# A change to a kernel

A Trainium2 kernel in Tile. Each change is traced through the code before it is run; then its result is given, and at the end why.

## The inputs

From the reference program:

~~~python
D_MODEL = 1024
BATCH = 1
SEQ = 2048
DEPTH = 1
ATTN_HEADS = 8
ATTN_KV_HEADS = 2
HEAD_DIM = 64
ATTN_GROUP = ATTN_HEADS // ATTN_KV_HEADS
ATTN_WIDTH = ATTN_HEADS * HEAD_DIM
KV_WIDTH = ATTN_KV_HEADS * HEAD_DIM
ROT_DIM = HEAD_DIM // 4
ROPE_THETA = 500000.0
IDX_HEADS = 4
IDX_DIM = 64
TOPK_MAX = 256
Q_BLOCK = 128
SSM_HEADS = 16
SSM_HEAD_DIM = 64
SSM_WIDTH = SSM_HEADS * SSM_HEAD_DIM
SSM_GROUPS = 4
SSM_HEADS_PER_GROUP = SSM_HEADS // SSM_GROUPS
SSM_STATE = 64
CONV_K = 4
CHUNK = 128
CONV_WIDTH = SSM_WIDTH + 2 * SSM_GROUPS * SSM_STATE
N_BRANCH = 2
EPS = 1e-6
SPLIT_SIZES = (ATTN_WIDTH, KV_WIDTH, KV_WIDTH, ATTN_WIDTH,
               IDX_HEADS * IDX_DIM, IDX_DIM, IDX_HEADS,
               SSM_WIDTH, SSM_WIDTH, SSM_GROUPS * SSM_STATE, SSM_GROUPS * SSM_STATE, SSM_HEADS,
               N_BRANCH * D_MODEL)
IN_WIDTH = sum(SPLIT_SIZES)
SPLIT_OFFSETS = tuple(int(o) for o in np.cumsum(SPLIT_SIZES)[:-1])
_drawn_inputs = setup_inputs
def setup_inputs(seed: int = 0) -> dict:
    key = jax.random.key(seed)
    ks = jax.random.split(key, 16)
    f32 = jnp.float32
    x = jax.random.normal(ks[0], (BATCH, SEQ, D_MODEL), f32)
    offset = jax.random.randint(ks[1], (BATCH, 1), 0, 4096, dtype=jnp.int32)
    positions = jnp.arange(SEQ, dtype=jnp.int32)[None, :] + offset
    norm_w = 1.0 + 0.02 * jax.random.normal(ks[2], (DEPTH, D_MODEL), f32)
    w_in = jax.random.normal(ks[3], (DEPTH, D_MODEL, IN_WIDTH), f32) * D_MODEL ** -0.5
    gate_bias = 0.01 * jax.random.normal(ks[4], (DEPTH, N_BRANCH * D_MODEL), f32)
    conv_w = jax.random.normal(ks[5], (DEPTH, CONV_K, CONV_WIDTH), f32) * CONV_K ** -0.5
    conv_b = 0.01 * jax.random.normal(ks[6], (DEPTH, CONV_WIDTH), f32)
    u = jax.random.uniform(ks[7], (DEPTH, SSM_HEADS), f32)
    dt0 = jnp.exp(u * (jnp.log(0.1) - jnp.log(0.001)) + jnp.log(0.001))
    dt_bias = dt0 + jnp.log(-jnp.expm1(-dt0))
    a_log = jnp.log(jax.random.uniform(ks[8], (DEPTH, SSM_HEADS), f32, 1.0, 16.0))
    d_skip = 1.0 + 0.1 * jax.random.normal(ks[9], (DEPTH, SSM_HEADS), f32)
    ssm_norm_w = 1.0 + 0.02 * jax.random.normal(ks[10], (DEPTH, SSM_WIDTH), f32)
    w_branch_a = jax.random.normal(ks[11], (DEPTH, ATTN_WIDTH, D_MODEL), f32) * ATTN_WIDTH ** -0.5
    w_branch_b = jax.random.normal(ks[12], (DEPTH, SSM_WIDTH, D_MODEL), f32) * SSM_WIDTH ** -0.5
    w_out = jax.random.normal(ks[13], (DEPTH, D_MODEL, D_MODEL), f32) * D_MODEL ** -0.5
    final_norm_w = 1.0 + 0.02 * jax.random.normal(ks[14], (D_MODEL,), f32)
    return {"x": x, "positions": positions, "norm_w": norm_w, "w_in": w_in, "gate_bias": gate_bias,
            "conv_w": conv_w, "conv_b": conv_b, "dt_bias": dt_bias, "a_log": a_log, "d_skip": d_skip,
            "ssm_norm_w": ssm_norm_w, "w_branch_a": w_branch_a, "w_branch_b": w_branch_b,
            "w_out": w_out, "final_norm_w": final_norm_w}
def setup_inputs(seed=0):
    import zlib
    import numpy as np
    out = dict(_drawn_inputs(seed))
    spreads = {}
    factors = {'norm_w': 3.604,
     'gate_bias': 27.472,
     'conv_b': 26.036,
     'ssm_norm_w': 94.564,
     'final_norm_w': 23.659,
     'd_skip': 27.241}
    for name, (base, spread) in spreads.items():
        noise = np.random.default_rng([zlib.crc32(name.encode()), seed]).standard_normal(out[name].shape)
        drawn = base * np.exp(spread * noise) if base else spread * noise
        out[name] = __import__('jax').numpy.asarray(drawn.astype(out[name].dtype))
    for name, factor in factors.items():
        out[name] = (out[name] * factor).astype(out[name].dtype)
    return out
~~~

## The kernel

This version passes the check below. Parts that the changes do not touch are left out, as marked.

~~~python
import math
from contextlib import ExitStack
import numpy as _np
import concourse.bass as bass
import concourse.tile as tile
from concourse import mybir
from concourse.masks import make_identity
FT = mybir.dt.float32
F16 = mybir.dt.float16
BF = mybir.dt.bfloat16
I32 = mybir.dt.int32
U8 = mybir.dt.uint8
I8 = mybir.dt.int8
AF = mybir.ActivationFunctionType
OP = mybir.AluOpType
AX = mybir.AxisListType
PSUM = bass.MemoryType.PSUM
DRAM = bass.MemoryType.DRAM
P = 128
S = 2048
D = 1024
NT = S // P
KC = D // P
H = 8
G = 2
HD = 64
IH = 4
NH = 16
# ... lines 29 to 32 left out
C_ZB, C_XB, C_BB, C_CB, C_DT, C_GT = 1604, 2628, 3652, 3908, 4164, 4180
TINY = 2.0 ** -126
BIG = 3.0e38
def MARK(label):
    pass
def _chain(*gens):
    for g in gens:
        yield from g
def _run_all(gen):
    while True:
        try:
            next(gen)
        except StopIteration as e:
            return e.value
def _take(gen, n):
    for _ in range(n):
# ... lines 49 to 62 left out
def _zip(a, b, na, nb):
    ia = ib = 0
    la = lb = True
    while la or lb:
        if la and (not lb or ia * nb <= ib * na):
            try:
                w = next(a)
                ia += 1
                yield w
            except StopIteration:
                la = False
        elif lb:
            try:
                w = next(b)
                ib += 1
                yield w
            except StopIteration:
                lb = False
def interleave(main, sides):
    total = max(1e-9, main[1])
    done, pos = 0.0, [0.0] * len(sides)
    for w in main[0]:
        done += w
        for k, (gen, ln) in enumerate(sides):
            while pos[k] is not None and pos[k] < ln * done / total:
                try:
                    pos[k] += next(gen)
                except StopIteration:
                    pos[k] = None
    for k, (gen, ln) in enumerate(sides):
        if pos[k] is not None:
            for _ in gen:
                pass
# ... lines 96 to 104 left out
XG = (0,), (1,), (2, 3)
SQE = "AVAA"
SPE = "PAAA"
TRE = "VA", "VA", "VA", "VA"
GB0 = 0
ORD = 'x0', 'p', 'b', 'x1', 'x2', 'x3', 'x'
# ... lines 111 to 131 stand in the diff
T_CNT = 4.5
F_FIN = 1.0
def hybrid_block(ctx, tc, a, out, dbg=None):
    nc = tc.nc
    V, A, PL, PE, SP = nc.vector, nc.scalar, nc.gpsimd, nc.tensor, nc.sync
    def pool(name, bufs, **kw):
        return ctx.enter_context(tc.tile_pool(name=name, bufs=bufs, **kw))
    x_d = a["x"][0]
    w_d = a["w_in"][0]
    cst = pool("cst", 1)
    dram = pool("dram", 1, space=DRAM)
    sm = pool("sm", 4)
    xctx = ExitStack()
    xp = xctx.enter_context(tc.tile_pool(name="xp", bufs=1))
    wpA = xctx.enter_context(tc.tile_pool(name="wpA", bufs=1))
    sctx = ExitStack()
    wsA = sctx.enter_context(tc.tile_pool(name="wsA", bufs=1))
    xsctx = ExitStack()
    xs = xsctx.enter_context(tc.tile_pool(name="xs", bufs=1))
    psc = ExitStack()
    psA = psc.enter_context(tc.tile_pool(name="psA", bufs=3, space=PSUM))
    psT = psc.enter_context(tc.tile_pool(name="psT", bufs=3, space=PSUM))
    psL = psc.enter_context(tc.tile_pool(name="psL", bufs=2, space=PSUM))
    def accps(shape, dt=FT):
        return psA.tile(shape, dt, name="acc", tag="acc")
    def trps(shape, dt=FT):
        return psT.tile(shape, dt, name="trp", tag="trp")
    def lgps0(shape, dt=FT):
        return psL.tile(shape, dt, name="lgp", tag="lgp")
    lgps = lgps0
    used = []
    wsc = cst.tile([P, 2 * 32], I32, name="wsc")
    wns = cst.tile([P, 32, KC], FT, name="wns")
# ... lines 165 to 183 left out
        for _ in range(3):
# ... lines 185 to 188 left out
    def weights_g(src, n, kc, name, stage, wp, wtag, junk=None):
# ... lines 190 to 198 left out
        ac = sm.tile([P, 1], FT, name=name + "a", tag="wac")
        A.activation(lo if junk is None else junk[0], st, AF.Square, accum_out=ac)
# ... lines 201 to 205 left out
        PE.matmul(pf, mxn, ac, start=True, stop=True)
# ... lines 207 to 246 left out
    id16 = cst.tile([P, P], F16, name="id16")
# ... lines 248 to 254 left out
    PL.affine_select(triu, triu, pattern=[[1, P]], compare_op=OP.is_ge, fill=0.0, base=0, channel_multiplier=-1)
# ... lines 256 to 267 left out
    mxs = mx[:, 1:2]
# ... lines 269 to 287 left out
        for _ in range(4):
# ... lines 289 to 301 left out
    def xstart():
# ... lines 303 to 305 left out
        def sq(k, o):
# ... lines 307 to 357 left out
        A.activation(th, xt, AF.Square, accum_out=ss)
        V.tensor_scalar(ss, ss, 2.0 ** -20 / D, EPS * 2.0 ** -20, OP.mult, OP.add)
        rs = rsqrt(ss, 1, "xr", p0)
        A.activation(th, xt, AF.Copy, scale=rs)
# ... lines 362 to 365 left out
    def proj(ps, i, hi, lo, first=True, last=True):
# ... lines 367 to 394 left out
    def dt_steps(b, pd):
# ... lines 396 to 413 left out
        A.activation(e, e, AF.Exp, scale=-1.0)
# ... lines 415 to 429 left out
        PE.matmul(pc, triu, fl(da), start=True, stop=True)
        V.tensor_copy(fl(acm[:, bs]), pc)
        pt_ = trps([P, N])
        PE.matmul(pt_, ones, fl(da), start=True, stop=True)
# ... lines 434 to 437 left out
        pv = pt_.rearrange("p (i j r) -> p i j r", j=NH // 2, r=2)
# ... lines 439 to 459 left out
    def conv(ps, m, cws, mi, cp, dst):
# ... lines 461 to 464 left out
        ac = cp.tile([P, 512], FT, name="cac", tag="cac")
# ... lines 466 to 471 left out
    def projT(ps, b, hi, lo, m, t0=0, t1=512):
# ... lines 473 to 490 left out
    X = {0}
    def load_i(c0, n, key, wp, tag, ws):
        MARK("ssdW")
        hi, lo, _, _ = yield from weights_g(w_d[:, c0:c0 + n], n, KC, key, ws, wp, tag)
        W[key] = hi, lo
    def load_dt(ws, wp):
        MARK("dt")
        hi, lo, _, inv = yield from weights_g(w_d[:, C_DT:C_DT + NH], NH, KC, "dt", ws, wp, "wd")
# ... lines 499 to 575 left out
        for hf in range(2):
# ... lines 577 to 579 left out
    def scan(u):
# ... lines 581 to 588 left out
        hs = slice(4 * g, 4 * g + 4)
# ... lines 590 to 639 left out
        def tail():
# ... lines 641 to 645 left out
            for k in range(4):
                MARK("ssdT")
                hl = sp.tile([P, 2, 256], F16, name="ohl")
# ... lines 649 to 682 left out
        while key not in W:
# ... lines 684 to 688 left out
    def idx_tiles(i0, i1, p1):
        for i in range(i0, i1):
# ... lines 691 to 698 left out
            hl = p1.tile([P, 6, 2, HD], F16, name="hl")
# ... lines 700 to 715 left out
    for k, _ in enumerate(xstart()):
# ... lines 717 to 719 left out
    if True:
        ra_ = dict(reuse_waits="tile")
        actx, cctx, ectx = ExitStack(), ExitStack(), ExitStack()
        sp = actx.enter_context(tc.tile_pool(name="sp", bufs=2, **ra_))
        xzp = actx.enter_context(tc.tile_pool(name="xzp", bufs=2, **ra_))
        bcp = actx.enter_context(tc.tile_pool(name="bcp", bufs=2, **ra_))
        cp = cctx.enter_context(tc.tile_pool(name="cp", bufs=2, **ra_))
        p0b = ectx.enter_context(tc.tile_pool(name="p0b", bufs=1, **ra_))
        pd = ectx.enter_context(tc.tile_pool(name="pd", bufs=1, **ra_))
        if True:
# ... lines 730 to 739 left out
            for u in range(-1, 15):
                tm = 20.6 if u % 2 == 0 else 30.8
                sides = []
                if u == -1:
                    sides.append((load_dt(pd, pd), 25))
                else:
                    while ("dt", u // 2 % 4) not in W:
                        next(xst, None)
                    sides.append((scan(u), 11))
                while (u + 1) // 2 % 4 not in X:
                    next(xst, None)
                if u == 9:
                    rope_tables(p0b.tile([P, D], FT, name="xt"))
                if u == 5:
                    wst[0] = _chain(load_bc(1, wsA), load_x(2, wsA), load_z(2, wsA), load_x(3, wsA), load_z(3, wsA))
                    next(wst[0], None)
                if u in (-1, 0, 6, 7, 8):
                    sides.append((_pace(wst[0], tm), tm))
                if u < 6:
                    sides.append((_pace(xst, tm), tm))
                if u == 14:
                    wst[0] = _chain(load_i(C_QI, 256, "iq", wpB, "w2", wsA), load_i(C_QI + 256, NI - 256, "ik", wpA, "w1", wsA))
                    sides.append((_pace(wst[0], tm), tm))
                    gz = projs(15)
                    interleave((_take(gz, 2), 10.2), sides)
# ... lines 765 to 767 left out
                    p1 = actx.enter_context(tc.tile_pool(name="p1a", bufs=2, **ra_))
                    interleave((_chain(gz, idx_tiles(0, NE, p1)), 10.4 + 3.4 * NE), [(scan_last(), SC15)])
                else:
                    interleave((gz if u == -1 else projs(u + 1), tm), sides)
        actx.close()
    psc.close()
    psA = psc.enter_context(tc.tile_pool(name="psA1", bufs=PA_, space=PSUM, reuse_waits="tile"))
    psT = psc.enter_context(tc.tile_pool(name="psT1", bufs=8 - PA_, space=PSUM, reuse_waits="tile"))
# ... lines 776 to 786 stand in the diff
    kk = kx.tile([P, 2, S], F16, name="kk")
    jkS = [kx.tile([P, KC, 256], I8, name="jkS")]
    for i in range(NE):
        load_k(i)
    MARK("topk")
    junkp = kx
    jkV = junkp.tile([P, S], U8, name="jkV")
    jkA = jkS[0].rearrange("p k n -> p (k n)")
    msk = dram.tile([NT, P, S], BF, name="msk")
    tie = junkp.tile([P, S], FT, name="tie")
    PL.iota(tie, pattern=[[1, S]], base=1, channel_multiplier=0, allow_small_or_imprecise_dtypes=True)
    V.tensor_scalar(tie, tie, -TINY, None, OP.mult)
# ... lines 799 to 812 stand in the diff
    cneg = cst.tile([P, 1], FT, name="cneg")
    V.memset(cneg, -(2.0 ** 60))
    nsel = cst.tile([P, NT], FT, name="nsel")
    V.memset(nsel, 0.0)
    bad = cst.tile([P, 1], I32, name="bad")
    qts = {}
    def load_q(i, lp):
        if i not in qts:
            qts[i] = lp.tile([P, IH, P], F16, name="qs", tag="qs")
            SP.dma_start_transpose(qts[i], hix[i, :, 0:IH * P])
        return qts[i]
    def scores(i, sc, lp, s1):
# ... lines 825 to 828 left out
        for c0 in range(0, n, 512):
            c1 = min(n, c0 + 512)
            for h in range(IH):
                ps = lgps([P, 512])
                PE.matmul(ps[:, :c1 - c0], qt[:, h], kk[:, 0, c0:c1], start=True, stop=False)
                PE.matmul(ps[:, :c1 - c0], qt[:, h], kk[:, 1, c0:c1], start=False, stop=True)
                r = lp.tile([P, 512], FT, name="r", tag="r")
                A.activation(r[:, :c1 - c0], ps[:, :c1 - c0], AF.Relu)
                V.scalar_tensor_tensor(sc[:, c0:c1], r[:, :c1 - c0], wix[:, i, h:h + 1],
                                       tie[:, c0:c1] if h == 0 else sc[:, c0:c1], OP.mult, OP.add,
                                       accum_out=s1[:, c0 // 512:c0 // 512 + 1] if h == IH - 1 else None)
# ... lines 840 to 844 left out
    nrm = cst.tile([P, 3], FT, name="nrm")
    od = dram.tile([P, 2, KC, D], F16, name="od")
    inv_o = []
    def early_weights():
# ... lines 849 to 853 left out
        for k, nm in enumerate(("w_branch_a", "w_branch_b", "w_out")):
# ... lines 855 to 863 left out
            ac = sm.tile([P, 1], FT, name=nm + "c", tag="wac")
# ... lines 865 to 874 left out
        for j in range(8):
# ... lines 876 to 878 left out
            hl = pre.tile([P, 2, KC, P], F16, name="phl", tag="phl")
# ... lines 880 to 885 left out
    def topk_group(tiles, scp, lp):
# ... lines 887 to 940 left out
        cnt, t1, t2, hf = st("cnt"), st("t1"), st("t2"), st("hf", 2)
# ... lines 942 to 955 left out
                    V.tensor_scalar(t1, lo, TINY if ps_ == "P" else -2049 * TINY, None, OP.max)
# ... lines 957 to 974 left out
        V.reciprocal(cs, cs)
        cand = lp.tile([P, ng, 9], FT, name="cand", tag="cand")
        V.tensor_copy(cand[:, :, 0], hi[:, 0])
        for k, i in enumerate(tiles):
            n = (i + 1) * P
            V.scalar_tensor_tensor(ysc[:, :n], sct[i], hi[:, 0, k:k + 1], sct[i], OP.is_ge, OP.subtract, reverse1=True)
# ... lines 981 to 986 left out
        V.tensor_tensor(oh, kz[:, 2, None, 0:9].to_broadcast([P, ng, 9]), t1[:, 0, :, None].to_broadcast([P, ng, 9]), OP.is_equal)
        V.tensor_reduce(t2[:, 0], oh, axis=AX.X, op=OP.add)
        V.tensor_tensor(oh, oh, cand, OP.mult)
        V.tensor_reduce(t1[:, 0], oh, axis=AX.X, op=OP.add)
        V.tensor_scalar(t2, t2, 1e38, -1e38, OP.mult, OP.add)
        V.tensor_tensor(t1, t1, t2, OP.add)
        for k, i in enumerate(tiles):
            n = (i + 1) * P
            mk = ysc.bitcast(BF)[:, k % 3 * S:(k % 3 + 1) * S] if k % 3 < 2 else lp.tile([P, S], BF, name="mk", tag="mk", bufs=1)
            V.scalar_tensor_tensor(mk[:, :n], sct[i], t1[:, 0, k:k + 1], cneg.to_broadcast([P, n]), OP.is_lt, OP.mult,
                                   accum_out=nsel[:, i:i + 1])
            SP.dma_start(msk[i, :, :n], mk[:, :n])
            yield F_FIN * 1.1 * n / 960
            MARK("topk")
    def topk_stream():
        for lo_, hi_ in ((2, 9), (9, 13), (13, 16)):
            yield from topk_group(list(range(lo_, hi_)), scp, lp)
            yield 8.0
    MARK("sect")
    qd = dram.tile([NT, P, H * HD], FT, name="qd")
    zd = dram.tile([NT, P, H * HD], FT, name="zd")
# ... lines 1008 to 1015 stand in the diff
        nsec.append(name)
        return weights_g(w_d[:, c0:c0 + n], n, KC, name, wsA, wpA, f"w{1 - len(nsec) % 2}", jkS)
    class gates:
        def __init__(self, k):
            self.k = k
        def prep(self):
            k = self.k
            self.hi, self.lo, _, inv_g = yield from sect(C_GT + 256 * k, 256, f"gt{k}")
            self.gi = cst.tile([P, 1], FT, name=f"gi{k}")
            V.tensor_scalar(self.gi, inv_g, 2.0 ** -10, None, OP.mult)
            self.gb = (kv if k == 7 else ev).tile([P, 256], FT, name="gb", tag=f"gb{k // 7}")
            SP.dma_start(self.gb, a["gate_bias"][:, 256 * k:256 * k + 256].to_broadcast([P, 256]))
        def tile(self, i, ps):
            k = self.k
            t = ev.tile([P, 2, 256], FT, name="gt", bufs=GTB[0])
            V.scalar_tensor_tensor(t, ps, self.gi, self.gb[:, None, :].to_broadcast([P, 2, 256]), OP.mult, OP.add)
            A.activation(t, t, AF.Tanh, scale=0.5)
            SP.dma_start(gd[i:i + 2, :, 256 * k:256 * k + 256].rearrange("i p n -> p i n"), t)
    class silu_a:
        def __init__(self, k):
            self.k = k
        def prep(self):
            k = self.k
            self.hi, self.lo, _, inv = yield from sect(C_ZA + 256 * k, 256, f"za{k}")
            self.z = cst.tile([P, 1], FT, name=f"zi{k}")
            V.tensor_scalar(self.z, inv, 2.0 ** -11, None, OP.mult)
        def tile(self, i, ps):
            k = self.k
            t = ev.tile([P, 2, 256], FT, name="zt2", tag="gt", bufs=GTB[0])
            A.activation(t, ps, AF.Tanh, scale=self.z)
            V.scalar_tensor_tensor(t, t, 1.0, ps, OP.add, OP.mult)
            SP.dma_start(zd[i:i + 2, :, 256 * k:256 * k + 256].rearrange("i p n -> p i n"), t)
    class keys:
        def prep(self):
            self.hi, self.lo, _, self.inv = yield from sect(C_K, 256, "kv")
        def tile(self, i, ps):
            t = ev.tile([P, 2, 4, HD], FT, name="kvt", tag="gt", bufs=GTB[0])
# ... lines 1053 to 1065 stand in the diff
    class queries:
        def __init__(self, k):
            self.k = k
        def prep(self):
            k = self.k
            self.hi, self.lo, _, self.inv = yield from sect(C_Q + 256 * k, 256, f"q{k}")
        def tile(self, i, ps):
            k = self.k
            t = ev.tile([P, 2, 4, HD], FT, name="qt2", tag="gt", bufs=GTB[0])
            A.activation(t, ps.rearrange("p i (h d) -> p i h d", d=HD), AF.Copy, scale=2.0 ** -15)
            rope(t, 4, i, ev, 2)
            SP.dma_start(qd[i:i + 2, :, 256 * k:256 * k + 256].rearrange("i p n -> p i n"), t.rearrange("p i h d -> p i (h d)"))
    def project(secs, preps):
        for _ in preps[0]:
            pass
        for k, sec in enumerate(secs):
            nxt = preps[k + 1] if k + 1 < len(secs) else iter(())
            for i in range(0, NT, 2):
                MARK("sect")
                ps = accps([P, 2, 256])
                for h in range(2):
                    proj(ps[:, h], i + h, sec.hi, sec.lo, h == 0, h == 1)
                    if h == 1:
                        sec.tile(i, ps)
                    if i + h in ((SQ0, *range(PF0, PF0 + 10)) if k == 0 else range(10)):
                        next(nxt, None)
                    if i + h in ((13, 15) if k == 0 else (9, 13)) and k + 2 < len(secs):
# ... lines 1093 to 1098 stand in the diff
    secs = [gates(k) for k in range(7)] + zas + qs_ + [kvs, gates(7)]
    preps = [sec.prep() for sec in secs]
    for i, _ in enumerate(idx_tiles(NE, NT, p1)):
        for _ in range((1, 0, 1, 0, 2, 2, 2, 2, 0, 0)[i]):
            next(preps[0])
        if i == 9:
            next(preps[1])
    ictx.close()
    xsctx.close()
    ev = sctx.enter_context(tc.tile_pool(name="ev", bufs=1, reuse_waits="tile"))
    pre = kctx.enter_context(tc.tile_pool(name="pre", bufs=1, side="right"))
    scp = kctx.enter_context(tc.tile_pool(name="scp", bufs=1, side="right"))
    lp = kctx.enter_context(tc.tile_pool(name="lp", bufs=2, side="right"))
    ptk = project(secs, preps)
    for _ in _take(ptk, PRE):
        pass
    interleave((_take(ptk, NTK - PRE), (NTK - PRE) * 2.6), [(topk_stream(), TK), (early_weights(), 68)])
    ra = cst.tile([P, 1], FT, name="ra")
    io = cst.tile([P, 1], FT, name="io")
    kctx.close()
    wb = pool("wb", 1, side="right", reuse_waits="tile")
    wpa = [wb.tile([P, 4, D], F16, name=f"wpa{k}") for k in range(2)]
    wpb = [wb.tile([P, KC, D], F16, name=f"wpb{k}") for k in range(2)]
    def late_weights():
# ... lines 1123 to 1130 left out
        na, nb_ = wns[:, 30, :4], wns[:, 31, :KC]
        for k in range(2):
            V.tensor_scalar(na[:, 2 * k:2 * k + 2], zas[k].z.to_broadcast([P, 2]), s_a, None, OP.mult)
        V.tensor_scalar(nb_, snw, s_b, None, OP.mult)
        jobs = [(a["w_branch_b"][0], KC, nb_, wpb, q) for q in range(4)] + [(a["w_branch_a"][0], 4, na, wpa, q) for q in range(4)]
# ... lines 1136 to 1140 left out
        for k, (_, kc, ns, dst, q) in enumerate(jobs):
            st, cs_ = sts.pop(0), slice(256 * q, 256 * q + 256)
            if k == PNK:
                ne = sm.tile([P, NT], FT, name="ne")
                V.tensor_tensor(ne, nsel, kz[:, 3], OP.not_equal)
                nb = sm.tile([P, 1], FT, name="nb")
                V.tensor_reduce(nb, ne, axis=AX.X, op=OP.add)
                pn = trps([P, 1])
                PE.matmul(pn, ones, nb, start=True, stop=True)
                V.tensor_scalar(bad, pn, 0.5, None, OP.is_gt)
            for c in range(kc):
                PL.tensor_scalar(dst[0][:, c, cs_], st[:, c], ns[:, c:c + 1], 0.0, OP.mult, OP.add)
                V.scalar_tensor_tensor(dst[1][:, c, cs_], st[:, c], ns[:, c:c + 1], dst[0][:, c, cs_], OP.mult, OP.subtract)
                yield 1
            if k + 2 < len(jobs):
                sts.append(load(*jobs[k + 2]))
    with tc.tile_pool(name="wsF", bufs=2, side="right", reuse_waits="tile") as wsF:
        jkS[0] = wsF.tile([P, KC, 256], I8, name="jkS2", bufs=1)
# ... lines 1159 to 1173 stand in the diff
        return psF.tile(shape, FT, name="fi2", tag="fi2")
    def rowscale(f2, name, pool_):
        t = pool_.tile([P, 1], I32, name=name + "t", tag="rs1")
        s = pool_.tile([P, 1], I32, name=name + "s", tag=name + "s")
        v = pool_.tile([P, 1], I32, name=name + "v", tag=name + "v")
        V.tensor_scalar(t, f2.bitcast(I32), 24, None, OP.logical_shift_right)
# ... lines 1180 to 1184 left out
    def split_T(src, s, t, dst, nb, pe=False):
        A.activation(t[:, 0], src, AF.Copy, scale=s)
        n = nb * P // (2 if nb == KC else 1)
        for c in range(0, nb * P, n):
            V.scalar_tensor_tensor(t[:, 1, c:c + n], src[:, c:c + n], s, t[:, 0, c:c + n], OP.mult, OP.subtract)
# ... lines 1190 to 1193 left out
        m = KC // nb
        for hl in range(0, 2, m):
            pp = lgps2([P, m, nb, P], F16)
            for a in range(m):
                for k in range(nb):
                    PE.transpose(pp[:, a, k], t[:, hl + a, k * P:(k + 1) * P], id16)
# ... lines 1200 to 1297 stand in the diff
        f2 = at.tile([P, 1], FT, name="f2a")
        A.activation(t[:, 1].bitcast(BF), oaf, AF.Square, accum_out=f2)
        s_a, v_a = rowscale(f2, "ra", at)
        va = ac.tile([P, 1], FT, name="va", bufs=NQ)
        V.tensor_copy(va, v_a)
        oT = ac.tile([P, 2, 4, P], F16, name="oT", bufs=NQ)
        yield
        yield from split_T(oaf, s_a, t, oT, 4, i == NT - 1)
# ... lines 1306 to 1351 stand in the diff
        MARK("finM")
        obt = fi.tile([P, 2, KC, P], F16, name="obt", bufs=1)
        SP.dma_start_transpose(obt.rearrange("p a k t -> p (a k) t"), obn[i].rearrange("t a d -> t (a d)"))
        mg = fi.tile([P, D], FT, name="mg", bufs=1)
        f2 = fi.tile([P, 2], FT, name="f2m")
        t = fi.tile([P, 2, D], F16, name="spm", bufs=1)
        for nh in range(2):
            cs_ = slice(512 * nh, 512 * nh + 512)
            gt = fi.tile([P, 2, 512], FT, name="gtl")
            SP.dma_start(gt, gd[i].rearrange("p (b n) -> p b n", b=2)[:, :, 512 * nh:512 * nh + 512])
            pa = fips([P, 512])
            for k in range(4):
                MARK("finM")
                PE.matmul(pa, oT[:, 0, k], wpa[0][:, k, cs_], start=(k == 0), stop=False)
                PE.matmul(pa, oT[:, 0, k], wpa[1][:, k, cs_], start=False, stop=False)
                PE.matmul(pa, oT[:, 1, k], wpa[0][:, k, cs_], start=False, stop=(k == 3))
                yield 0.64
            pb = fips([P, 512])
            for k in range(KC):
                MARK("finM")
                PE.matmul(pb, obt[:, 0, k], wpb[0][:, k, cs_], start=(k == 0), stop=False)
                PE.matmul(pb, obt[:, 0, k], wpb[1][:, k, cs_], start=False, stop=False)
                PE.matmul(pb, obt[:, 1, k], wpb[0][:, k, cs_], start=False, stop=(k == KC - 1))
                yield 0.64
            MARK("finM")
            f1 = fi.tile([P, 1], FT, name="f1")
# ... lines 1378 to 1381 left out
            A.activation(t[:, 1, cs_].bitcast(BF), mg[:, cs_], AF.Square, accum_out=f2[:, nh:nh + 1])
        V.tensor_tensor(f2[:, 0:1], f2[:, 0:1], f2[:, 1:2], OP.add)
        s_m, v_m = rowscale(f2[:, 0:1], "rm", fi)
        mT = fi.tile([P, 2, KC, P], F16, name="mT", bufs=1)
        yield from split_T(mg, s_m, t, mT, KC, i == NT - 1)
        st_[-1 - i] = (mT, v_m)
    def fin_O(i, fi):
        rows = slice(i * P, (i + 1) * P)
        mT, v_m = st_.pop(-1 - i)
        MARK("finO")
        xr = [fi.tile([P, 512], FT, name="xr", bufs=3) for _ in range(2)]
        for nh in range(2):
            SP.dma_start(xr[nh], x_d[rows, 512 * nh:512 * nh + 512])
        s1 = fi.tile([P, 2], FT, name="s1")
        sq = fi.tile([P, 512], BF, name="sq", bufs=1)
        for nh in range(2):
            cs_ = slice(512 * nh, 512 * nh + 512)
            pq = fips([P, 512])
            for k in range(KC):
                MARK("finO")
                PE.matmul(pq, mT[:, 0, k], wout[0][:, k, cs_], start=(k == 0), stop=False)
                PE.matmul(pq, mT[:, 0, k], wout[1][:, k, cs_], start=False, stop=False)
                PE.matmul(pq, mT[:, 1, k], wout[0][:, k, cs_], start=False, stop=(k == KC - 1))
                yield 0.64
            MARK("finO")
            f2 = fi.tile([P, 1], FT, name="f2")
            V.tensor_tensor(f2, v_m, io, OP.mult)
            V.scalar_tensor_tensor(xr[nh], pq, f2, xr[nh], OP.mult, OP.add)
            A.activation(sq, xr[nh], AF.Square, accum_out=s1[:, nh:nh + 1])
        V.tensor_scalar(s1[:, 0:1], s1[:, 0:1], s1[:, 1:2], None, OP.add)
        V.tensor_scalar(s1[:, 0:1], s1[:, 0:1], 1.0 / D, EPS, OP.mult, OP.add)
        rs = rsqrt(s1[:, 0:1], 1, "fr", fi)
        for nh in range(2):
            cs_ = slice(512 * nh, 512 * nh + 512)
# ... lines 1416 to 1423 stand in the diff
            for k in range(2):
                SP.dma_start(wout[k][:, c], od[:, k, c])
                yield
        SP.dma_start(fnw, a["final_norm_w"].rearrange("(o d) -> o d", o=1).to_broadcast([P, D]))
    def last(i):
        if i == NT - 1:
            flush()
        return
        yield
    def fin_stream(first):
        for i in range(NT):
            o = fin_O(i - 1, fi) if i else iter(())
            while i not in oTs:
                yield None
            if i == NT - 1:
                yield from _take(o, 8)
            mg_ = fin_M(i, fi)
            if i == 0:
                lw = load_out() if first else iter(())
                for w in mg_:
                    yield w
                    next(lw, None)
            elif i < NT - 1:
                yield from _take(mg_, MO)
                yield from _zip(mg_, o, ZM, 16)
            else:
                yield from mg_
                yield from o
        yield from fin_O(NT - 1, fi)
    GTB[0] = 4
    sctx.close()
# ... lines 1455 to 1495 stand in the diff
    def exact_topk(gp):
        nonlocal kk, tie, lgps
        lgps = lgps2
        kk = gp.tile([P, 2, S], F16, name="kk2", bufs=1)
        tie = gp.tile([P, S], FT, name="tie2", bufs=1)
        for i in range(NT):
            load_k(i)
        PL.iota(tie, pattern=[[1, S]], base=1, channel_multiplier=0, allow_small_or_imprecise_dtypes=True)
        V.tensor_scalar(tie, tie, -TINY, None, OP.mult)
        left = gp.tile([P, S], FT, name="left", bufs=1)
        PL.iota(left, pattern=[[-1, S]], base=S, channel_multiplier=0, allow_small_or_imprecise_dtypes=True)
        qts.clear()
        for i in range(2, NT):
            n = (i + 1) * P
            x = gp.tile([P, S], FT, name="xsc", tag="xsc", bufs=1)
            y = gp.tile([P, S], FT, name="ysc2", tag="ysc2", bufs=1)
            jk = gp.tile([P, S], U8, name="jk2", tag="jk2", bufs=1)
            s1 = gp.tile([P, 4], FT, name="s12", tag="s12")
            _run_all(scores(i, x, gp, s1))
# ... lines 1515 to 1519 left out
            for b in range(31, -1, -1):
# ... lines 1521 to 1523 left out
                V.tensor_scalar(jk[:, :n], x[:, :n], thr.bitcast(FT), 0.0, OP.is_ge, OP.add, accum_out=cnt)
                V.tensor_scalar(ge, cnt, 256.0, None, OP.is_ge)
# ... lines 1526 to 1531 left out
            V.tensor_scalar(jk[:, :n], x[:, :n], T, 0.0, OP.is_gt, OP.add, accum_out=cnt)
# ... lines 1533 to 1535 left out
            for b in range(11, -1, -1):
                V.tensor_scalar(t, t, 2.0 ** b, None, OP.add)
                V.tensor_scalar(jk[:, :n], y[:, :n], t, 0.0, OP.is_ge, OP.add, accum_out=cnt)
# ... lines 1539 to 1541 left out
            mk = gp.tile([P, S], BF, name="mk2", tag="mk2", bufs=1)
            V.scalar_tensor_tensor(mk[:, :n], x[:, :n], T, y[:, :n], OP.is_le, OP.mult)
            SP.dma_start(msk[i, :, :n], mk[:, :n])
    with tc.If(nc.values_load(bad[0:1, 0:1], min_val=0, max_val=1) > 0):
        with tc.tile_pool(name="gp", bufs=2) as gp:
# ... lines 1547 to 1550 left out
def _rank():
    from statistics import NormalDist
    n = _np.arange(1, S + 1)
# ... lines 1554 to 1556 left out
    c = _np.broadcast_to(_np.stack([k, -(2.0 ** 60) * _np.maximum((k + 1) * P - TOPK, 0)]), (P, 2, NT))
    return _np.ascontiguousarray(_np.concatenate([r, c], 1), dtype=_np.float32)
CONSTS = {"rank": _rank}
_INS = ["x", "positions", "norm_w", "w_in", "gate_bias", "conv_w", "conv_b", "dt_bias", "a_log", "d_skip",
        "ssm_norm_w", "w_branch_a", "w_branch_b", "w_out", "final_norm_w"]
# ... lines 1562 to 1568 stand in the diff
        arrays["in_" + name] = v
        aps[name] = nc.dram_tensor("in_" + name, v.shape, mybir.dt.from_np(v.dtype), kind="ExternalInput").ap()
    for name, f in CONSTS.items():
        v = f()
        arrays["in_" + name] = v
        aps[name] = nc.dram_tensor("in_" + name, v.shape, FT, kind="ExternalInput").ap()
    o = nc.dram_tensor("out_x", (S, D), FT, kind="ExternalOutput").ap()
# ... lines 1576 to 1579 left out
    return r.results[0]["out_x"].reshape(1, S, D)
~~~

## The check

Each version is built for the chip and then run in the instruction-level simulator with its race detector on. The run must end, and the outputs must be finite and agree with the reference within bounds. A version can fail by a data race, a semaphore race, a deadlock, NaN or inf, wrong values, a read of memory that it has not written, or a refusal by the build. The simulator fills memory that was never written with NaN and refuses most reads of bytes that still belong to an earlier tile. Tile gives a tile its slot at its first write; tiles of one tag take their slots in the order in which the code first writes them, while other ready work may be reordered; a deadlock over slots is found when the kernel is built. The race detector takes semaphore waits and drains, with what follows from them, as order. Queue order serves between TensorE's matmuls and transposes, except in the row-tile case below; on another engine it does not order a compute instruction's write after an earlier compute instruction's read, whatever the distance. It also counts as data races, when nothing orders them, two engines on one PSUM bank and 32-partition quadrant, reads included; two matmuls from different row tiles of one tiling mode into one bank and quadrant; and two Pool instructions in which different Q7 cores both read or both write the same 16 partitions, the cores being counted from each operand's start partition. A wait on an engine's compute instruction covers its earlier compute instructions. Most reads of SBUF or PSUM bytes last written under another tensor's name are refused, padding included.

## Change 1, to the kernel above

~~~diff
--- before.py
+++ after.py
@@ -111,21 +111,16 @@
 EK = 4
 PRE2 = 8
 PNK = 3
-PLD = 2
 SQ0 = 5
 PF0 = 6
 NA = 2
-LAG = 3
-PB = 3
+LAG = 2
+CH = 1024
+XB = 3
+TB = 3
 SPY = 2.0
-QY = 0.3
-PHA = 4
-PL_ = 2
-PQ_ = 2
-PM = 0
-XO = 0
+PL_ = 4
 PA_ = 6
-A_F = 1.2
 XT = 2.0, 8.0
 DVE0 = 1000.0
 T_OPS = 1.5
@@ -776,11 +771,6 @@
     lgps = accps
     MARK("idx")
     kv = pool("kv", 1, side="right", reuse_waits="tile")
-    lnb = kv.tile([P, 1], FT, name="lnb")
-    V.memset(lnb, 8 * math.log(2.0))
-    q2t = [kv.tile([P, H, P], F16, name="q2t")]
-    for t in q2t:
-        V.memset(t, 0.0)
     kctx = ExitStack()
     kx = kctx.enter_context(tc.tile_pool(name="kx", bufs=1, side="right", reuse_waits="tile"))
     p1 = ictx.enter_context(tc.tile_pool(name="p1", bufs=2, reuse_waits="tile"))
@@ -799,14 +789,9 @@
     cbias = cst.tile([P, P], FT, name="cbias")
     V.memset(cbias, 0.0)
     PL.affine_select(cbias, cbias, pattern=[[-1, P]], compare_op=OP.is_ge, fill=-BIG, base=0, channel_multiplier=1)
-    cmask = cst.tile([P, P], BF, name="cmask")
+    cmask = cst.tile([P, 2 * P], BF, name="cmask")
     V.memset(cmask, 0.0)
-    PL.affine_select(cmask, cmask, pattern=[[-1, P]], compare_op=OP.is_ge, fill=-(2.0 ** 60), base=0, channel_multiplier=1)
-    idb = cst.tile([P, P], BF, name="idb")
-    V.tensor_copy(idb, id16)
-    cmaskT = cst.tile([P, 1, P], BF, name="cmaskT")
-    V.memset(cmaskT, 0.0)
-    PL.affine_select(cmaskT[:, 0], cmaskT[:, 0], pattern=[[1, P]], compare_op=OP.is_ge, fill=-(2.0 ** 60), base=0, channel_multiplier=-1)
+    PL.affine_select(cmask[:, P:], cmask[:, P:], pattern=[[-1, P]], compare_op=OP.is_ge, fill=-(2.0 ** 60), base=0, channel_multiplier=1)
     ysc = junkp.tile([P, S], FT, name="ysc")
     kz = cst.tile([P, 4, NT], FT, name="kz")
     SP.dma_start(kz, a["rank"])
@@ -1008,8 +993,7 @@
     gd = dram.tile([NT, P, 2 * D], FT, name="gd")
     KK = kv.tile([P, G, 2, S], F16, name="KK")
     KHt, K2t = ([KK[:, g, j] for g in range(G)] for j in range(2))
-    Vt = kv.tile([P, NT, G, 130], F16, name="Vt")
-    V.memset(Vt, 1.0)
+    Vt = kv.tile([P, NT, G, 2 * HD], F16, name="Vt")
     nsec = []
     GTB = [3]
     def sect(c0, n, name):
@@ -1053,13 +1037,12 @@
             A.activation(t, ps.rearrange("p i (h d) -> p i h d", d=HD), AF.Copy, scale=2.0 ** -15)
             rope(t[:, :, 0:2], 2, i, ev, 2)
             ks = ev.tile([P, 2, G, 2, P], F16, name="kst", tag="gt", bufs=GTB[0])
-            PL.memset(ks[:, :, :, 1, 66:128], 0.0)
-            PL.memset(ks[:, :, :, 1, 64:66], 2.0 ** 15)
             for hf in range(2):
                 V.tensor_copy(ks[:, :, :, 0, hf * 64:hf * 64 + 64], t[:, :, 0:2])
-            V.tensor_tensor(ks[:, :, :, 1, 0:64], t[:, :, 0:2], ks[:, :, :, 0, 0:64], OP.subtract)
+            for hf in range(2):
+                V.tensor_tensor(ks[:, :, :, 1, hf * 64:hf * 64 + 64], t[:, :, 0:2], ks[:, :, :, 0, 0:64], OP.subtract)
             V.tensor_copy(Vt[:, i:i + 2, :, 0:64], t[:, :, 2:4])
-            V.tensor_tensor(Vt[:, i:i + 2, :, 65:129], t[:, :, 2:4], Vt[:, i:i + 2, :, 0:64], OP.subtract)
+            V.tensor_tensor(Vt[:, i:i + 2, :, 64:128], t[:, :, 2:4], Vt[:, i:i + 2, :, 0:64], OP.subtract)
             for k in range(2):
                 SP.dma_start_transpose(KK[:, :, :, (i + k) * P:(i + k + 1) * P].rearrange("p g j t -> p (g j) t"),
                                        ks[:, k].rearrange("p g j n -> p (g j n)"))
@@ -1093,6 +1076,7 @@
                         next(preps[k + 2])
                     yield 2.6
     qsc = [cst.tile([P, 1], FT, name=f"qsc{k}") for k in range(2)]
+    nqsc = [cst.tile([P, 1], FT, name=f"nqsc{k}") for k in range(2)]
     kvs = keys()
     qs_ = [queries(k) for k in range(2)]
     zas = [silu_a(k) for k in range(2)]
@@ -1159,15 +1143,15 @@
         interleave((_take(ptk, 192 - EK - NTK), (192 - EK - NTK) * 2.6), [(late_weights(), 48)])
     for k in range(2):
         V.tensor_scalar(qsc[k], qs_[k].inv, kvs.inv, HD ** -0.5 * 2.0 ** 10, OP.mult, OP.mult)
+        V.tensor_scalar(nqsc[k], qsc[k], -1.0, None, OP.mult)
     V.tensor_scalar(ra, ra, kvs.inv, None, OP.mult)
     MARK("wfin")
     psc.close()
     psL = pool("psL2", PL_, space=PSUM, reuse_waits="tile")
-    psQ = pool("psQ", PQ_, space=PSUM, reuse_waits="tile") if PQ_ else psL
     psO = pool("psO", 2, space=PSUM, reuse_waits="tile")
-    psA = psc.enter_context(tc.tile_pool(name="psS", bufs=6 - PL_ - PQ_, space=PSUM, reuse_waits="tile"))
+    psA = psc.enter_context(tc.tile_pool(name="psS", bufs=6 - PL_, space=PSUM, reuse_waits="tile"))
     fi = at = pw = None
-    lag = 1
+    wide = 2 * P
     def lgps2(shape, dt=FT):
         return psL.tile(shape, dt, name="lg2", tag="lg2")
     def fips(shape):
@@ -1200,98 +1184,80 @@
             A.copy(dst[:, hl:hl + m], pp)
             yield KC * 0.056
     NQ = 3
-    st_, oTs, mts = {}, {}, {}
-    def load_mt(i):
-        mts[i] = at.tile([P, NT, P], BF, name="mkt")
-        SP.dma_start_transpose(mts[i][:, 0:i + 1], msk[i, :, 0:(i + 1) * P])
-    def att_A(i):
+    st_, oTs, mks, Qs, pend, tails = {}, {}, {}, {}, [], []
+    LNB = 8 * math.log(2.0)
+    def load_mk(i):
+        mks[i] = at.tile([P, wide if wide < S else S], BF, name="mka")
+        SP.dma_start(mks[i][:, :(i + 1) * P], msk[i, :, :(i + 1) * P])
+    def prep_q(i):
         MARK("attA")
-        n = (i + 1) * P
-        nck = (n + 511) // 512
-        q32 = at.tile([P, H, HD], FT, name="q32")
+        q32 = at.tile([P, H, HD], FT, name="q32", bufs=1)
         SP.dma_start(q32.rearrange("p h d -> p (h d)"), qd[i])
-        mk = None
-        if i >= 2:
-            mk = at.tile([P, n if lag == 1 else S], BF, name="mka", bufs=1)
-            SP.dma_start(mk[:, :n], msk[i, :, :n])
-            if lag > 1:
-                load_mt(i)
         yield 1.0
         MARK("attA")
         q1 = at.tile([P, H, 2, HD], F16, name="q1", bufs=1)
-        q2 = q2t[0]
         V.tensor_copy(q1[:, :, 0], q32)
         V.tensor_tensor(q1[:, :, 1], q32, q1[:, :, 0], OP.subtract)
-        A.copy(q2[:, :, 0:64], q1[:, :, 0])
-        yield 0.5
+        yield 1.0
         MARK("attA")
-        Q1 = ac.tile([P, H, P], F16, name="Q1", bufs=2)
-        SP.dma_start_transpose(Q1, q1.rearrange("p h a d -> p (h a d)"))
-        yield QY
-        mxs_ = at.tile([P, H, 4], FT, name="mxs")
-        for h in range(H):
-            for c in range(nck):
-                MARK("attA")
-                c0, c1 = c * 512, min(n, c * 512 + 512)
-                ps = psQ.tile([P, 512], FT, name="lq", tag="lq" if PQ_ else "lg2")
-                PE.matmul(ps[:, :c1 - c0], Q1[:, h], KHt[h // 4][:, c0:c1], start=True, stop=True)
-                jk = pw.tile([P, 512], BF, name="jk", tag="jk", bufs=1)
-                if i >= 2:
-                    V.tensor_tensor_reduce(jk[:, :c1 - c0], ps[:, :c1 - c0], mk[:, c0:c1], 1.0, -BIG, OP.add, OP.max, mxs_[:, h, c:c + 1])
-                else:
-                    if i == 1:
-                        V.tensor_reduce(mxs_[:, h, 1:2], ps[:, 0:P], axis=AX.X, op=OP.max)
-                    V.tensor_tensor_reduce(jk[:, :P], ps[:, n - P:n], cmask, 1.0, -BIG, OP.add, OP.max, mxs_[:, h, 0:1])
-                yield (c1 - c0) / 2400
-        MARK("attA")
-        rm = at.tile([P, H], FT, name="rm")
-        V.tensor_reduce(rm, mxs_[:, :, :(2 if i == 1 else nck)], axis=AX.X, op=OP.max)
-        V.tensor_scalar(rm, rm, -(2.0 ** -15), None, OP.mult)
-        V.tensor_copy(q2[:, :, 64], rm)
-        V.tensor_tensor(q2[:, :, 65], rm, q2[:, :, 64], OP.subtract)
-        yield 0.5
-        MARK("attA")
-        Q2 = ac.tile([P, H, P], F16, name="Q2", bufs=2)
-        SP.dma_start_transpose(Q2, q2.rearrange("p h n -> p (h n)"))
-        st_[i] = (Q1, Q2)
-        yield 0.5
-    pend, plo, tails = [], [], []
-    def pv():
-        MARK("attB")
-        if len(plo) >= (PLD if lag > 1 else 1):
-            pv_lo()
-        i, g, j, ph, pl, B = pend.pop(0)
-        if j == 0:
-            B["po"] = [psO.tile([P, 2, 256], FT, name="po", tag="po") for _ in range(2)]
-        for h in range(4):
-            PE.matmul(B["po"][h // 2][:, h % 2, 0:129], ph[:, h], Vt[:, j, g, 0:129], start=(j == 0 and h % 2 == 0), stop=False)
-        plo.append((i, g, j, pl, B))
-        while j == i and plo:
-            pv_lo()
-    def pv_lo():
-        i, g, j, pl, B = plo.pop(0)
-        po, oa = B["po"], B["oa"]
-        for h in range(4):
-            PE.matmul(po[h // 2][:, h % 2, 0:65], pl[:, h], Vt[:, j, g, 0:65], start=False, stop=(j == i and h % 2 == 1))
-        if j == i:
+        Qs[i] = ac.tile([P, H, P], F16, name="Q1", bufs=2)
+        SP.dma_start_transpose(Qs[i], q1.rearrange("p h a d -> p (h a d)"))
+        yield 1.0
+    def weights_h(i, h, B):
+        n = (i + 1) * P
+        g = h // 4
+        xm = pw.tile([P, wide], FT, name="xm", bufs=XB if wide == S else 2)
+        mxs_ = at.tile([P, 4], FT, name="mxs", bufs=4)
+        c = 0
+        for c0 in range(0, n, 512):
+            MARK("attL")
+            c, c1 = c0 // 512, min(n, c0 + 512)
+            ps = lgps2([P, 512])
+            PE.matmul(ps[:, :c1 - c0], Qs[i][:, h], KHt[g][:, c0:c1], start=True, stop=False)
+            PE.matmul(ps[:, :c1 - c0], Qs[i][:, h], K2t[g][:, c0:c1], start=False, stop=True)
+            mk = mks[i][:, c0:c1] if i >= 2 else cmask[:, 2 * P - n:]
+            V.tensor_tensor_reduce(xm[:, c0:c1], ps[:, :c1 - c0], mk, 1.0, mxs_[:, c - 1:c] if c else -BIG, OP.add, OP.max, mxs_[:, c:c + 1])
+            yield (c1 - c0) * 0.85e-3
+        MARK("attL")
+        nb = at.tile([P, 1], FT, name="nb", bufs=4)
+        V.tensor_scalar(nb, mxs_[:, c:c + 1], nqsc[g], LNB, OP.mult, OP.add)
+        A.activation(xm[:, :n], xm[:, :n], AF.Exp, bias=nb, scale=qsc[g], accum_out=B["den"][:, h:h + 1])
+        parts = []
+        for k0 in range(0, n, CH):
+            w = min(CH, n - k0)
+            hl = pw.tile([P, 2 * min(CH, wide)], F16, name="hl", bufs=2)
+            A.copy(hl[:, :w], xm[:, k0:k0 + w])
+            PL.tensor_tensor(hl[:, w:2 * w], xm[:, k0:k0 + w], hl[:, :w], OP.subtract)
+            pT = pw.tile([P, 2 * min(CH, wide) // P, P], F16, name="pT", bufs=TB)
+            SP.dma_start_transpose(pT[:, :2 * w // P], hl[:, :2 * w])
+            parts.append((k0 // P, w // P, pT))
+        pend.append((i, h, parts, B))
+    def values_h():
+        i, h, parts, B = pend.pop(0)
+        g, r = h // 4, h % 4
+        if r == 0:
+            B["po"] = psO.tile([P, 4, P], FT, name="po", tag="po")
+        po = B["po"]
+        for j0, nb_, pT in parts:
+            for b in range(nb_):
+                MARK("attV")
+                j = j0 + b
+                PE.matmul(po[:, r], pT[:, b], Vt[:, j, g], start=(r == 0 and j == 0), stop=False)
+                PE.matmul(po[:, r, 0:HD], pT[:, nb_ + b], Vt[:, j, g, 0:HD], start=False, stop=(r == 3 and j == i))
+                if b % 4 == 3 or b == nb_ - 1:
+                    yield (b % 4 + 1) * 0.086
+        if r == 3:
+            MARK("attV")
             rc = at.tile([P, 4], FT, name="rc")
-            for b in range(2):
-                pob = po[b]
-                oag = oa[:, 4 * g + 2 * b:4 * g + 2 * b + 2]
-                rcb = rc[:, 2 * b:2 * b + 2]
-                V.reciprocal(rcb, pob[:, :, 64])
-                if XO == 2:
-                    for h in range(2):
-                        A.activation(oag[:, h], pob[:, h, 0:64], AF.Copy, scale=rcb[:, h:h + 1])
-                        V.scalar_tensor_tensor(oag[:, h], pob[:, h, 65:129], rcb[:, h:h + 1], oag[:, h], OP.mult, OP.add)
-                else:
-                    V.tensor_copy(oag, pob[:, :, 0:64])
-                    V.tensor_tensor(oag, oag, pob[:, :, 65:129], OP.add)
-                    (V if XO else PL).tensor_tensor(oag, oag, rcb[:, :, None].to_broadcast([P, 2, HD]), OP.mult)
+            oag = B["oa"][:, 4 * g:4 * g + 4]
+            V.reciprocal(rc, B["den"][:, 4 * g:4 * g + 4])
+            A.copy(oag, po[:, :, 0:HD])
+            V.tensor_tensor(oag, oag, po[:, :, HD:2 * HD], OP.add)
+            PL.tensor_tensor(oag, oag, rc[:, :, None].to_broadcast([P, 4, HD]), OP.mult)
             if g == G - 1:
                 tails.append(tail(i, B))
     def tail(i, B):
-        MARK("attB")
+        MARK("attT")
         oaf = B["oa"].rearrange("p h d -> p (h d)")
         V.tensor_tensor(oaf, oaf, B["za"].rearrange("p h d -> p (h d)"), OP.mult)
         t = at.tile([P, 2, H * HD], F16, name="spa", bufs=1)
@@ -1306,46 +1272,22 @@
         oTs[i] = (oT, va)
     def flush():
         while pend:
-            pv()
+            _run_all(values_h())
         while tails:
             _run_all(tails.pop(0))
-    def att_B(i):
-        Q1, Q2 = st_.pop(i)
-        mt = mts.pop(i, None)
-        MARK("attB")
-        B = {"za": at.tile([P, H, HD], FT, name="za"), "oa": at.tile([P, H, HD], FT, name="oa", bufs=1)}
-        SP.dma_start(B["za"].rearrange("p h d -> p (h d)"), zd[i])
-        for g in range(G):
-            for j in range(i + 1):
-                MARK("attB")
-                js = slice(j * P, (j + 1) * P)
-                hs = slice(4 * g, 4 * g + 4)
-                ps = lgps2([P, 4, P])
-                masked = i >= 2 or j == i
-                PE.matmul(ps, KHt[g][:, js], Q1[:, hs], start=True, stop=False)
-                onP = masked and j % 8 < PM
-                PE.matmul(ps, K2t[g][:, js], Q2[:, hs], start=False, stop=not onP)
-                p32 = pw.tile([P, 4, P], FT, name="p32", bufs=PB if lag > 1 else 2)
-                if masked:
-                    mb = (mt[:, j:j + 1] if i >= 2 else cmaskT).to_broadcast([P, 4, P])
-                    if onP:
-                        PE.matmul(ps, idb, mb, start=False, stop=True)
-                    else:
-                        V.tensor_tensor(p32, ps, mb, OP.add)
-                A.activation(p32, p32 if masked and not onP else ps, AF.Exp, bias=lnb, scale=qsc[g])
-                ph = pw.tile([P, 4, P], F16, name="ph", bufs=lag + 1 if lag > 1 else 2)
-                pl = pw.tile([P, 4, P], F16, name="pl", bufs=lag + 1 + PLD if lag > 1 else 3)
-                if j % 4 < PHA:
-                    A.copy(ph, p32)
-                else:
-                    PL.tensor_scalar(ph, p32, 1.0, 0.0, OP.mult, OP.add)
-                PL.tensor_tensor(pl, p32, ph, OP.subtract)
-                pend.append((i, g, j, ph, pl, B))
-                if len(pend) > lag:
-                    pv()
+    def att(i):
+        B = {"den": at.tile([P, H], FT, name="den", bufs=2)}
+        n = i + 1
+        for h in range(H):
+            v = values_h() if len(pend) >= (LAG if wide == S else 1) else iter(())
+            for w in _zip(weights_h(i, h, B), v, (n + 3) // 4, (n + 3) // 4):
                 if tails and next(tails[0], True) is True:
                     tails.pop(0)
-                yield 1.0
+                yield w
+            if h == LAG:
+                B["za"] = at.tile([P, H, HD], FT, name="za", bufs=1)
+                B["oa"] = at.tile([P, H, HD], FT, name="oa", bufs=1)
+                SP.dma_start(B["za"].rearrange("p h d -> p (h d)"), zd[i])
     def fin_M(i, fi):
         rows = slice(i * P, (i + 1) * P)
         oT, v_a = oTs.pop(i)
@@ -1416,8 +1358,8 @@
             V.scalar_tensor_tensor(xr[nh], xr[nh], rs, fnw[:, cs_], OP.mult, OP.mult)
             SP.dma_start(out[rows, cs_], xr[nh])
         yield 0.1
-    tA = lambda i: 2.0 + QY + 8 * (i + 1) * P / 2400
-    tB = lambda i: 2.0 * (i + 1)
+    tA = 3.0
+    tB = lambda i: 8 * (i + 1) * (0.85 * 0.128 + 0.086)
     T_FIN = 12 * 2 * 0.64 + 8 * 2 * 0.64 + 1.4
     def load_out():
         for c in range(KC):
@@ -1455,41 +1397,43 @@
     ac = pool("ac", 1, side="right", reuse_waits="tile")
     def early_att():
         for i in range(NA):
-            yield from att_A(i)
-            yield from att_B(i)
+            yield from prep_q(i)
+            yield from att(i)
             flush()
-        yield from att_A(NA)
+        yield from prep_q(NA)
     with tc.tile_pool(name="ev2", bufs=1, reuse_waits="tile") as ev, tc.tile_pool(name="at0", bufs=1, reuse_waits="tile") as at, \
             tc.tile_pool(name="pw0", bufs=2, reuse_waits="tile") as pw:
         ea = early_att()
         next(ea)
         for _ in _take(ptk, PRE2):
             pass
-        interleave((ptk, (16 + EK - PRE2) * 2.6), [(ea, sum(tA(i) + tB(i) for i in range(NA)) + tA(NA) - 1)])
+        interleave((ptk, (16 + EK - PRE2) * 2.6), [(ea, sum(tA + tB(i) for i in range(NA)) + tA - 1)])
     xctx.close()
     psc.close()
-    psF = pool("psF", 6 - PL_ - PQ_, space=PSUM, reuse_waits="tile")
+    psF = pool("psF", 6 - PL_, space=PSUM, reuse_waits="tile")
     wf = pool("wf", 1, reuse_waits="tile")
     wout = [wf.tile([P, KC, D], F16, name=f"wo{k}") for k in range(2)]
     fnw = wf.tile([P, D], FT, name="fnw")
     def attention(first):
-        nonlocal fi, at, pw, lag
-        lag = LAG
+        nonlocal fi, at, pw, wide
+        wide = S
         with tc.tile_pool(name="fi", bufs=2, reuse_waits="tile") as fi, tc.tile_pool(name="at", bufs=2, reuse_waits="tile") as at, \
                 tc.tile_pool(name="pw", bufs=3, reuse_waits="tile") as pw:
             if not first:
-                _run_all(att_A(0))
+                _run_all(prep_q(0))
             i0 = NA if first else 0
             if first:
-                load_mt(NA)
+                load_mk(NA)
             fs = fin_stream(first)
             wt = [max(tB(i), T_MIN) for i in range(NT)]
             rate = (NT - 1) * T_FIN / sum(wt[i0:])
             for i in range(i0, NT):
                 sides = [(_pace(fs, rate * wt[i]), rate * wt[i])]
                 if i + 1 < NT:
-                    sides.append((att_A(i + 1), A_F * tA(i + 1)))
-                interleave((_chain(att_B(i), last(i)), tB(i)), sides)
+                    if i + 1 >= 2 and i + 1 not in mks:
+                        load_mk(i + 1)
+                    sides.append((prep_q(i + 1), 1.25 * tA))
+                interleave((_chain(att(i), last(i)), tB(i)), sides)
             for _ in fs:
                 pass
     attention(True)
@@ -1562,7 +1506,7 @@
 def kernel(**inputs):
     import concourse.bacc as _bacc
     from concourse.bass_utils import run_bass_kernel_spmd as _run
-    nc = _bacc.Bacc("TRN2", target_bir_lowering=False, num_devices=1)
+    nc = _bacc.Bacc("TRN2", target_bir_lowering=False, num_devices=1, dynamic_dma_scratch_size=1024)
     arrays, aps = {}, {}
     for name in _INS:
         v = _np.ascontiguousarray(inputs[name])
~~~

### Trace

1. The hunks in order.
 - Constants: `LAG = 2`, `CH = 1024`, `XB = 3`, `TB = 3`, `PL_ = 4`; `PLD`, `PB`, `PHA`, `PQ_` and others go.
 - Setup: `lnb` and `q2t` go; `cmask` becomes [P, 256]; `idb` and `cmaskT` go.
 - `Vt` becomes [.., 128] without its memset; `ks` holds the low key half twice.
 - `nqsc` is added; `psQ` goes; `wide` replaces `lag`.
 - `att_A`/`att_B`/`pv`/`pv_lo` become `prep_q`, `weights_h`, `values_h`, `att`. New tags: `mka`, `xm`, `mxs`, `nb`, `hl`, `pT`, `den`, `po` of [P, 4, P].
 - `tA` and `tB` change; `early_att` and `attention` call the new generators, with `load_mk` filling the dict `mks`.
 - `dynamic_dma_scratch_size=1024`.

2. Constants: does a deleted name survive in a printed line? `mts`, `plo`, `lnb`, `q2t`, `idb` and `cmaskT` occur only in removed lines, and `lag` is gone from the `nonlocal`. Nothing printed is left dangling.

3. `cmask`: the mask for i = 0 is `cmask[:, 2 * P - n:]` = columns 128..255, the triangle. For i = 1 it is all 256, with zeros first. `V.memset` covers the whole tile, then `PL.affine_select` rewrites the upper half. Shapes match `ps[:, :n]`.

4. `Vt` and `ks`: is anything read unwritten now that the memsets are gone? `Vt[..., 0:64]` and `Vt[..., 64:128]` are both written per pair of tiles, which is all 128 columns. In `ks`, plane 0 gets hf = 0, 1 from the copies, and plane 1 gets both halves from the second loop. Every byte that the transpose reads is written. A query column holds its high part on partitions 0-63 and its low part on 64-127, so `KHt` plus `K2t` give (qh+ql)(kh+kl).

5. PSUM: `psL2` 4 + `psO` 2 + `psS` (later `psF`) 6-4 = 2, together 8 banks. `po` is 4·128·4 = 2048 bytes, one bank. Only r = 0, j = 0 has `start`. The Trainium skill's PSUM page says that `first_mm` clears the bits over the whole bank, so r = 1..3 overwrite their disjoint columns at j = 0 and then accumulate. The low product adds into columns 0:64 after the high product has written them, and matmuls land in program order. This is right. `A.copy(oag, po...)` comes after the last of the four heads.

6. `weights_h` operands: `tensor_tensor_reduce` takes one PSUM input and one SBUF input, which fits the one-PSUM-input rule. Its initial value becomes `mxs_[:, c - 1:c]`, a [P, 1] fp32 value from the previous chunk. Whether the builder takes an AP there is not printed. GpSimd's `tensor_tensor` reads `xm` and `hl`, both SBUF. Exp gets bias `nb` = -max·qsc + ln 256, so its largest value is 256, which fits fp16. `den` sums the same exponentials, so the factor cancels in the reciprocal. Masked entries near -2^60 go to 0.

7. Space: `pw` is `xm` 3·8 + `hl` 2·4 + `pT` 3·4 = 44 KiB, against about 17 before (`jk` 1, `p32` 6, `ph` 4, `pl` 6). `at` falls by about 8 KiB, `Q2` frees 4 and `q2t` frees 2. The net is about +13 KiB, and the DMA scratch falls from the SBUF page's 16 KiB to 1 KiB, returning 15. The full total cannot be formed from the printed lines.

8. `pT` with `TB = 3`: for n > 1024 each head makes two parts. Heads h-1 and h then want four slots. Part (h,1) must wait for the matmuls on (h-1,0), which are traced in the next trip. Is that a cycle? Those matmuls need `pT` (h-1,0), `Vt` and `po`, none of which depends on (h,1). The scores of head h+1 need `Qs`, `KK` and the mask only. Other ready work may move ahead of the blocked transpose, so this one drains.

9. `za`/`oa` with `bufs=1`: the new `za` is written after h = 2 of tile i. The tail of tile i-1 is appended at h = 1, when (i-1, 7) ends. At i = 3, trip h = 2 has one yield from `weights_h` and one from `values_h`, so `next(tails[0])` runs twice. The first call consumes `za`. The second enters `split_T`, whose printed reads of `src` come in its opening loop, a single trip for nb = 4. The old tile's printed reads precede the new write. `oa` for tile i is first written at r = 3 of g = 0, later still.

10. `oT`, three slots: `tB(i)` equals the sum of the yields, 8(i+1)(0.1088+0.086), so the final stream keeps the same share of each tile as it had. No new shortage shows.

11. `mks`, first call. `attention(True)` runs `load_mk(2)`; then at i = 2..14 `load_mk(i + 1)` fills 3..15. The tag `mka` has the pool's `bufs=2`, so mks[4] takes the slot of mks[2], mks[5] that of mks[3], and so on. Within this call mks[2] is read last in `att(2)`, after mks[3] is loaded and before mks[4] is loaded at i = 3. That closes for the first call.

12. `mks`, second call. The exact path sits under `with tc.If(nc.values_load(bad...) > 0)`, and `attention` has a `first` argument with an `if not first:` branch. The call itself is in the left-out lines 1547-1550, but that parameter has no other use. Those lines are unchanged from a passing kernel that had no name `mks`, so they cannot clear it. Does any printed line remove entries? `weights_h` does `mk = mks[i][:, c0:c1]` without a pop, and neither `att` nor `flush` touches the dict. The removed code did `mts.pop(i, None)` and loaded anew in `att_A`.

13. By hand with first = False: `i0 = 0` and no `load_mk(NA)`. At i = 0, i+1 = 1 fails `>= 2`. At i = 1, i+1 = 2 passes, but `i + 1 not in mks` is false, since key 2 stays from the first call. The same holds for 3..15. No mask is loaded, and `att(2)` to `att(15)` inside the If read tiles of the first call's `at` pool, which was closed at the end of its `with`.

14. What that does at the build: the If body is traced whether or not `bad` is 1. A tile's release depends on all its accessors, so mks[2] is now released only after the read inside the If. The write of mks[4] in the first call needs that slot. The If is scheduled as one unit and also reads mks[4]. So mks[4]'s write waits for the If, and the If waits for mks[4]'s write. Unlike step 8, no reordering helps, since the If cannot be split. Other outcomes would be an outright refusal of a tile from a closed pool, or, if the builder let it through, a pass whenever `bad` is 0.

15. Scratch hunk: the printed DMAs are issued from SP, and the DMA page puts the descriptor rings in SBUF only for GpSimd-issued DMAs. No printed line needs the lost 15 KiB.

16. Weighing: the arithmetic, PSUM flags, `pT` and `za` close. The stale `mks` entries are certain on every schedule, because they are met while tracing. The forecast is a slot deadlock over `mka`, found at the build; a refusal for using a closed pool's tile is second, and the unproved AP operand of step 6 is behind it.

Verdict before the run: it deadlocks (chance of passing: 17 in 100).

### Result

The version deadlocked.

~~~text
DeadlockException: Deadlock detected!
Tile mka_18916 (needed by I-18917, InstDMACopy from kernel.py::1191) is waiting for a slot of tag 'mka' (without tag= or offset=, a tile's tag is its name) of pool 'at' (bufs=2); all of that tag's slots are held by mka_18572, mka_18574.
Tile Q1_19983 (needed by I-19984, InstDmaTransposeAnt from kernel.py::1204) is waiting for a slot of tag 'Q1' (without tag= or offset=, a tile's tag is its name) of pool 'ac' (bufs=2); all of that tag's slots are held by Q1_19119, Q1_19526.
Tile q32_20637 (needed by I-20638, InstDMACopy from kernel.py::1195) is waiting for a slot of tag 'q32' (without tag= or offset=, a tile's tag is its name) of pool 'at' (bufs=1); all of that tag's slots are held by q32_20182.
Tile q1_20314 (needed by I-20315, InstTensorCopy from kernel.py::1199) is waiting for a slot of tag 'q1' (without tag= or offset=, a tile's tag is its name) of pool 'at' (bufs=1); all of that tag's slots are held by q1_19866.
Tile lg2_19398 (needed by I-19399, InstMatmult from kernel.py::1216) is waiting for a slot of tag 'lg2' (without tag= or offset=, a tile's tag is its name) of pool 'psL2' (bufs=4); all of that tag's slots are held by lg2_19304, lg2_19338, lg2_19355, lg2_19376.
Tile za_19906 (needed by I-19908, InstDMACopy from kernel.py::1290) is waiting for a slot of tag 'za' (without tag= or offset=, a tile's tag is its name) of pool 'at' (bufs=1); all of that tag's slots are held by za_19470.
Tile obt_20837 (needed by I-20838, InstDmaTransposeAnt from kernel.py::1296) is waiting for a slot of tag 'obt' (without tag= or offset=, a tile's tag is its name) of pool 'fi' (bufs=1); all of that tag's slots are held by obt_20266.
Tile gtl_20842 (needed by I-20843, InstDMACopy from kernel.py::1303) is waiting for a slot of tag 'gtl' (without tag= or offset=, a tile's tag is its name) of pool 'fi' (bufs=2); all of that tag's slots are held by gtl_20271, gtl_20493.
[cut]
~~~

## Trying a fix

Steps 12 to 14 found it: mka_18572 and mka_18574 are mks[2] and mks[3], held for the stale reads inside the If; mka_18916 is mks[4]. Its wait stalls lg2_19398 and the others shown before the cut. Each attention call must start with mks empty; Qs is refilled already.

~~~diff
--- before.py
+++ after.py
@@ -1417,4 +1417,5 @@
     def attention(first):
         nonlocal fi, at, pw, wide
+        mks.clear()
         wide = S
         with tc.tile_pool(name="fi", bufs=2, reuse_waits="tile") as fi, tc.tile_pool(name="at", bufs=2, reuse_waits="tile") as at, \
~~~

With the dict emptied, a call with first False loads masks 2 to 15 into its own pool at i = 1 to 14, and the first call's tiles end at their last reads there. No space or slot is added beyond what the first call's pools have. The risk is a second fault behind the deadlock: pT with three slots and two parts a head, the race check over the new code, or the running maximum's AP operand. These weigh less than the cured fault. Chance of passing: 69 in 100.

The patched version passed the check.

The pass confirms that emptying `mks` removes the deadlock and that the masks and `pT` slots fit; the patched version was not run on a chip. The patch cures the fault and gives up nothing of the change. "Each attention call must start with mks empty" is too strong: dropping `i + 1 not in mks`, so that each call reloads, should also do, untried. That a second call exists rests on left-out lines; the pass bears it out, since `mks` is already empty when the first call starts and clearing it there changes nothing.

## Why change 1 failed

The deciding rule is Tile's: a tile is released only after all its accessors, and what stands in a `tc.If` is scheduled as one unit. The message names the slots and their holders, not the late reader; that comes from the code.

Before the change each entry of `mts` was loaded in `att_A`, or by `load_mt(NA)` at the start of the first call, and taken out by `mts.pop(i, None)` in `att_B`, so no entry outlived its call.

On a chip. The build stops while the instructions are being ordered, so no program exists and nothing reaches a chip.

The trace in hindsight. Steps 11 to 14 decided it. They rest partly on the left-out call of `attention`, which the `first` parameter implies.

Step 10 is false: "`tB(i)` equals the sum of the yields". With `LAG = 2`, in a steady tile six heads of tile i and two of tile i-1 are consumed, so the sum is 8(i+1)·0.1088 + (8i+6)·0.086, which is 0.172 less.

The pass of the patched version settles the doubt of step 6 about the AP initial value. The alternatives in step 14 did not occur. Step 1 is wrong to list `mka`, `mxs` and `po` as new tags: the removed lines already used these names, `mxs` and `po` with other shapes, and `mka` with `bufs=1`. Step 8 is too narrow where it says that the scores of head h+1 need "`Qs`, `KK` and the mask only": they also need slots of `lg2`, `xm` and `mxs`. Step 9 misplaces one read: `A.activation(t[:, 0], src, AF.Copy, scale=s)` stands ahead of the loop in `split_T`, which does not change its conclusion. The conclusions of steps 8 and 9, that `pT` and `za` cause no deadlock, are borne out by the pass.

To carry over. When a change caches tiles in a Python dict behind a `not in` test, check whether the function that fills it is traced a second time, here inside a `tc.If`: an entry that a later call reads again gains a late reader, and its slot is not released before that read; if the late reader also waits for a tile that needs the slot, the build deadlocks.
